# A change to a kernel

A Trainium2 kernel in raw Bass. Each change is traced through the code before it is run; then its result is given, and at the end why.

## The inputs

From the reference program:

~~~python
D_MODEL = 1024
BATCH = 1
SEQ = 512
DEPTH = 2
GRID_W = 64
CTX_LEN = 256
HEAD_DIM = 64
RET_HEADS = 4
RET_W = RET_HEADS * HEAD_DIM
ATT_Q_HEADS = 8
ATT_KV_HEADS = 2
ATT_GROUP = ATT_Q_HEADS // ATT_KV_HEADS
ATT_W = ATT_Q_HEADS * HEAD_DIM
KV_W = ATT_KV_HEADS * HEAD_DIM
CM_GROUPS = 4
CM_CH = 64
CM_W = CM_GROUPS * CM_CH
MIX_W = RET_W + ATT_W + CM_W
IN_SPLITS = (RET_W, RET_W, RET_W, RET_W, ATT_W, KV_W, KV_W, CM_W, CM_W)
IN_W = 4 * RET_W + ATT_W + 2 * KV_W + 2 * CM_W
CHUNK = 128
WINDOW = 128
BLOCK = 128
FFN_HID = -(-8 * D_MODEL // (3 * 256)) * 256
ROPE_BASE = 10000.0
AX_PAIRS = HEAD_DIM // 4
EPS = 1e-6
kernel_name = 'hymba_style_retention_swa_gmlp_dit_trunk'
F32 = jnp.float32
_drawn_inputs = setup_inputs
def setup_inputs(seed: int = 0) -> dict:
    key = jax.random.key(seed)
    ks = jax.random.split(key, 22)
    nrm = lambda k, shape, s: jax.random.normal(k, shape, F32) * s
    base_logit = jnp.log(jnp.exp2(5.0 + jnp.arange(RET_HEADS, dtype=F32)) - 1.0)
    return {
        'x': nrm(ks[0], (BATCH, SEQ, D_MODEL), 1.0),
        'c': nrm(ks[1], (BATCH, D_MODEL), 1.0),
        'ctx': nrm(ks[2], (BATCH, CTX_LEN, D_MODEL), 1.0),
        'c_ctx': nrm(ks[3], (D_MODEL,), 1.0),
        'w_mod': nrm(ks[4], (DEPTH, D_MODEL, 6 * D_MODEL), 0.5 * D_MODEL ** -0.5),
        'b_mod': nrm(ks[5], (DEPTH, 6 * D_MODEL), 0.02),
        'norm1_g': 1.0 + nrm(ks[6], (DEPTH, D_MODEL), 0.02),
        'norm2_g': 1.0 + nrm(ks[7], (DEPTH, D_MODEL), 0.02),
        'w_in': nrm(ks[8], (DEPTH, D_MODEL, IN_W), D_MODEL ** -0.5),
        'ret_decay_f': base_logit + nrm(ks[9], (DEPTH, RET_HEADS), 0.1),
        'ret_decay_b': base_logit + nrm(ks[10], (DEPTH, RET_HEADS), 0.1),
        'ret_norm_g': 1.0 + nrm(ks[11], (DEPTH, RET_W), 0.02),
        'attn_sink': nrm(ks[12], (DEPTH, ATT_Q_HEADS), 0.5),
        'cm_norm_g': 1.0 + nrm(ks[13], (DEPTH, CM_W), 0.02),
        'cm_w_s': nrm(ks[14], (DEPTH, CM_GROUPS, CHUNK, CHUNK), CHUNK ** -0.5),
        'cm_b_s': 1.0 + nrm(ks[15], (DEPTH, CM_GROUPS, CHUNK), 0.1),
        'w_out': nrm(ks[16], (DEPTH, MIX_W, D_MODEL), MIX_W ** -0.5),
        'w_gate': nrm(ks[17], (DEPTH, D_MODEL, FFN_HID), D_MODEL ** -0.5),
        'w_up': nrm(ks[18], (DEPTH, D_MODEL, FFN_HID), D_MODEL ** -0.5),
        'w_down': nrm(ks[19], (DEPTH, FFN_HID, D_MODEL), FFN_HID ** -0.5),
        'final_norm_g': 1.0 + nrm(ks[20], (D_MODEL,), 0.02),
    }
def setup_inputs(seed=0):
    import zlib
    import numpy as np
    out = dict(_drawn_inputs(seed))
    spreads = {}
    factors = {'norm1_g': 6.922,
     'norm2_g': 6.584,
     'ret_norm_g': 8.0,
     'attn_sink': 8.0,
     'cm_norm_g': 8.0,
     'cm_b_s': 3.667,
     'final_norm_g': 2.953}
    for name, (base, spread) in spreads.items():
        noise = np.random.default_rng([zlib.crc32(name.encode()), seed]).standard_normal(out[name].shape)
        drawn = base * np.exp(spread * noise) if base else spread * noise
        out[name] = __import__('jax').numpy.asarray(drawn.astype(out[name].dtype))
    for name, factor in factors.items():
        out[name] = (out[name] * factor).astype(out[name].dtype)
    return out
~~~

## The kernel

This version passes the check below. Parts that the changes do not touch are left out, as marked.

~~~python
from contextlib import ExitStack
import concourse.bass as bass
from concourse import mybir
F32 = mybir.dt.float32
F32R = mybir.dt.float32r
ALU = mybir.AluOpType
ACT = mybir.ActivationFunctionType
AX_X = mybir.AxisListType.X
P = 128
D = 1024
KC = D // P
DEPTH = 2
SX = 512
SC = 256
NT = SX + SC
HD = 64
EPS = 1e-6
SCALE = HD ** -0.5
FFN = 2816
FSTEPS = FFN // 256
IN_W = 2304
MASKED = -1e30
C_RQ, C_RK, C_RV, C_RG, C_AQ, C_AK, C_CU, C_CV = 0, 256, 512, 768, 1024, 1536, 1792, 2048
PANELS = ["rv", "rk", "akav", "rq", "cv", "cu", "aq0", "aq1", "rg"]
# ... lines 25 to 30 stand in the diff
K_ALL = 3458
DIST_W = 896
class Chain:
    def __init__(self, eng, sem):
        self.eng, self.sem, self.n, self.shift = eng, sem, 0, 0
    def then(self, ins):
        ins.then_inc(self.sem, 1)
        self.n += 1
        return ins
    def wait(self):
        self.eng.wait_ge(self.sem, self.n + self.shift)
    def link(self, ins):
        self.then(ins)
        self.wait()
        return ins
def trunk(nc, x, c, ctx_in, c_ctx, w_mod, b_mod, norm1_g, norm2_g, w_in, ret_decay_f, ret_decay_b, ret_norm_g,
          attn_sink, cm_norm_g, cm_w_s, cm_b_s, w_out, w_gate, w_up, w_down, final_norm_g, consts, out):
    stack = ExitStack()
    with stack:
# ... lines 50 to 52 left out
        def sem(name):
            if name not in sems:
                sems[name] = stack.enter_context(nc.semaphore(name))
            return sems[name]
        def overlay(specs, under=()):
            with ExitStack() as phase:
                for name, shape, dt in list(under) + list(specs):
                    t = phase.enter_context(nc.sbuf_tensor(name, shape, dt))
                    made[name] = t
            return [made[s[0]] for s in specs if not s[0].startswith("n")]
        made = {}
        K = sb("consts_sb", [P, K_ALL])
        xT = sb("xT", [P, KC, NT])
        zh = sb("zh", [P, KC, NT], F32R)
        zl = sb("zl", [P, KC, NT], F32R)
        raw = [sb(f"raw{i}", [P, 2048]) for i in range(2)]
        wh = [sb(f"wh{i}", [P, 2, 1024], F32R) for i in range(2)]
        wl = [sb(f"wl{i}", [P, 2, 1024], F32R) for i in range(2)]
        wsT = sb("wsT", [P, DEPTH, 512])
        bsb = sb("bsb", [P, DEPTH, 2, P])
        vcol = sb("vcol", [P, N_ROWS + N_BROWS])
# ... lines 74 to 78 left out
        lg = sb("lg", [P, 16])
        nlg = sb("nlg", [P, 16])
# ... lines 81 to 85 left out
        blk = K[:, K_BLK:K_BLK + P]
        sel = K[0:4, K_SEL:K_SEL + 2]
        dist = K[:, K_DIST:K_DIST + DIST_W]
# ... lines 89 to 100 left out
        overlay(norm_bufs)
        norm_later = tuple(made[n] for n in ("nsq", "nacc", "nrb", "nxz"))
# ... lines 103 to 120 stand in the diff
            ("hh", [P, 2, 2, NT], F32R), ("hl", [P, 2, 2, NT], F32R), ("gs", [P, NT], F32), ("hf", [P, NT], F32),
            ("raw_d", [P, 2048], F32), ("raw_m", [P, 2048], F32), ("wh_d", [P, 2, 1024], F32R),
            ("wl_d", [P, 2, 1024], F32R), ("wh_m", [P, 2, 1024], F32R), ("wl_m", [P, 2, 1024], F32R)])
        fz, = overlay([("fz", [P, KC, SX], F32)], under=[(n + "_f", s, d) for n, s, d in norm_bufs])
        otok, = overlay([("otok", [P, 4, D], F32)],
                        under=[(n + "_g", s, d) for n, s, d in norm_bufs] + [("fz_g", [P, KC, SX], F32)])
        ps = stack.enter_context(nc.psum_tensor("ps", [P, 8, 512], F32))
        def parts(l_or_w):
            return [(0, SX, 0)] + ([(SX, NT, 1)] if l_or_w else [])
# ... lines 130 to 135 left out
        A_IN = [0, NP_IN + 4 + FSTEPS]
        A_OUT = [a + NP_IN for a in A_IN]
        A_GATE = [a + 4 for a in A_OUT]
        N_MODB = 2 * NP_IN
        B_UP = [N_MODB, N_MODB + FSTEPS]
        J_IN, J_FFN = 4, 4 + NP_IN
# ... lines 142 to 148 left out
        def _(sp):
            def startup_panel(q):
                dst = [raw[0], raw[1], raw_s][q % 3]
# ... lines 152 to 161 left out
            rows = 0
            for v, n in ((norm1_g.rearrange("l (k p) -> (l k) p", p=P), 16), (norm2_g.rearrange("l (k p) -> (l k) p", p=P), 16),
                         (final_norm_g.rearrange("(k p) -> k p", p=P), 8), (ret_norm_g.rearrange("l (k p) -> (l k) p", p=P), 4),
                         (cm_norm_g.rearrange("l (k p) -> (l k) p", p=P), 4)):
                sp.dma_start(rows_a[rows:rows + n, :], v).then_inc(sem("ld_small"), 16)
# ... lines 167 to 209 left out
            def load_out(l, p):
                a_free(A_OUT[l] + p)
                dst = raw[0][:, :].rearrange("p (k n) -> p k n", k=KC)
                cols = slice(256 * p, 256 * p + 256)
                sp.dma_start(dst[:, 0:2, :], wout_v[l][:, 0:2, cols]).then_inc(sem(f"ld_out{l}"), 16)
                for part in range(2):
                    rows = w_out[l, 256 + 256 * part:512 + 256 * part, cols].rearrange("(k p) n -> p k n", p=HD)
# ... lines 217 to 248 left out
            for l in range(DEPTH):
# ... lines 250 to 255 left out
                sp.wait_ge(sem("use_a"), 2 * A_GATE[l])
# ... lines 257 to 270 left out
                             otok[:, t, 512 * half:512 * half + 512]).then_inc(sem("stored"), 16)
# ... lines 272 to 277 stand in the diff
                return buf[:, :].rearrange("p (k j n) -> p j k n", k=KC, j=2)[:, h]
# ... lines 279 to 305 left out
            for l in range(DEPTH):
                if l:
                    norm(2, NT)
# ... lines 309 to 314 stand in the diff
                lo_b(B_UP[l], 0)
                lo_b(B_UP[l], 1)
# ... lines 317 to 337 left out
        def _(act):
            ch = Chain(act, sem("act_chain"))
            def copy(dst, src):
                return nc.scalar.activation(dst, src, ACT.Copy)
# ... lines 342 to 345 left out
            def hi_a(a, h, loaded, value, first=False):
# ... lines 347 to 349 left out
                else:
                    act.wait_ge(sem("use_a"), 2 * a + h - 1)
                copy(slot_half(wh[0], h), raw_half(raw[0], h)).then_inc(sem("hiA"), 1)
            def hi_modb(b, h, first=False):
# ... lines 354 to 356 left out
                else:
                    act.wait_ge(sem("use_b"), 2 * b + h - 1)
                copy(wh[1][:, h, :], raw[1][:, 1024 * h:1024 * h + 1024]).then_inc(sem("hiB"), 1)
            def hi_b(l, s, h):
                act.wait_ge(sem(f"ld_up{l}"), 16 * (s + 1))
                act.wait_ge(sem("use_b"), 2 * (B_UP[l] + s) + h - 1)
# ... lines 363 to 419 left out
            for l in range(DEPTH):
# ... lines 421 to 434 left out
                for p, name in enumerate(PANELS):
                    for h in range(2):
                        n = 2 * p + h
                        act.wait_ge(sem("use_a"), 2 * (a0 + p) + h + 1)
# ... lines 439 to 445 left out
                        if is_rope:
                            dst = {"rk": rk[:, h], "rq": rq[:, h], "akav": ak, "aq0": aq[:, h], "aq1": aq[:, 2 + h]}[name]
                            if ctx:
                                copy(dst[:, SX:NT], pc)
                            if rope_n >= 2:
                                act.wait_ge(sem(f"rope_done{l}"), rope_n - 1)
                            copy(rtmp[:, rope_n % 2, :], px).then_inc(sem(f"ev_in{l}"), 1)
                            rope_n += 1
                        else:
                            func = {"cv": ACT.Gelu_apprx_tanh, "cu": ACT.Gelu_apprx_tanh, "rg": ACT.Silu}.get(name, ACT.Copy)
                            dst = {"rv": vT[:, h], "akav": vT[:, 2], "cv": vT[:, h], "cu": cu[:, h], "rg": rg[:, h]}[name]
                            if name == "cv" and h == 0:
                                act.wait_ge(sem(f"vtr_mm{l}"), 3)
                            if ctx:
                                nc.scalar.activation(dst[:, SX:NT], pc, func)
                            nc.scalar.activation(dst[:, 0:SX], px, func).then_inc(sem(f"ev_in{l}"), 1)
                        if l == 0 and h == 0:
                            hi_modb(2 * p + 1, 0)
                            hi_modb(2 * p + 1, 1)
# ... lines 465 to 492 stand in the diff
                    nc.scalar.activation(TC[:, b, :], dist[:, 0:640], ACT.Exp, bias=blg[:, i:i + 1], scale=lg[:, i:i + 1])
                    if h:
# ... lines 495 to 513 stand in the diff
                def softmax(u):
                    i, kv = units[u]
                    wd = len(local(i)) * P + SC
# ... lines 517 to 525 left out
                def after(u):
                    nonlocal g
                    i, kv = units[u]
                    for kk in range(len(local(i)) + 2):
# ... lines 530 to 532 left out
                        copy(pT[:, kk, :], ps[:, 5 + g % 2, :]).then_inc(sem(f"at_pt{l}"), 1)
                        g += 1
                    if kv == 1:
                        act.wait_ge(sem(f"at_o{l}"), u + 1)
# ... lines 537 to 544 stand in the diff
                        a = A_OUT[l] + p + 1
                        if p < 3:
# ... lines 547 to 561 left out
                def chunk(s, h, par):
                    n = 2 * s + h
                    act.wait_ge(sem("use_b"), 2 * (B_UP[l] + s) + h + 1)
                    act.wait_ge(sem(f"ev_h{l}"), n + 1)
                    nc.scalar.activation(gs[:, 0:SX], ps[:, 3 * h, :], ACT.Silu).then_inc(sem(f"gs_rdy{l}"), 1)
                    if l == 0:
                        nc.scalar.activation(gs[:, SX:NT], ps[:, 3 * h + 2, 0:SC], ACT.Silu).then_inc(sem(f"gs_rdy{l}"), 1)
                    return n
                def chunk_hi(s, h, par):
                    n = 2 * s + h
                    act.wait_ge(sem(f"ev_h{l}"), n + 2)
                    copy(hh[:, par, h, 0:W], hf[:, 0:W]).then_inc(sem(f"hh_rdy{l}"), 1)
# ... lines 574 to 608 left out
        def _(dve):
# ... lines 610 to 616 left out
                dve.wait_ge(sem("mod_fin"), J + 1)
                b = vcol[:, bass.ds(N_ROWS + 4 * J, 4)].unsqueeze(2).to_broadcast([P, 4, 2])
                V.tensor_tensor(modcol[:, bass.ds(4 * J, 4), :],
                                ps[:, MODCOLS[0], 256:264].rearrange("p (i s) -> p i s", i=4), b, ALU.add).then_inc(sem("modcol_rdy"), 1)
# ... lines 621 to 629 left out
            def add_square(u, k, W):
                nsq, nacc = (norm_later if u else norm_start)[0:2]
                dve.wait_ge(sem("nsq_rdy"), 8 * u + k + 1)
                if k:
                    dve.wait_ge(sem("nacc_rdy"), 8 * u + k)
                    ins = V.tensor_tensor(nacc[:, 0:W], nacc[:, 0:W], nsq[:, k % 2, 0:W], ALU.add)
# ... lines 636 to 701 left out
            def norm(u, W):
# ... lines 703 to 706 left out
                if u < 4:
                    dve.wait_ge(sem("modcol_rdy"), (J_IN, J_FFN, 24, 24)[u])
# ... lines 709 to 716 left out
                if u == 4:
                    for k in range(KC):
                        V.scalar_tensor_tensor(fz[:, k, :], xT[:, k, 0:SX], vcol[:, R_NF + k:R_NF + k + 1], nrb[:, 0:SX],
                                               ALU.mult, ALU.mult).then_inc(sem("fz_rdy"), 1)
                    return
                sh = 48 * l + KC * (3 if second else 0)
                def lo(k):
                    if k in Z_DVE:
                        dve.wait_ge(sem("nzf_rdy"), 8 * u + k + 1)
                        dve.wait_ge(sem("zh_rdy"), 8 * u + k + 1)
                        V.tensor_tensor(zl[:, k, 0:W], nxz[:, k % 3, 0:W], zh[:, k, 0:W].bitcast(F32), ALU.subtract
                                        ).then_inc(sem("z_dve"), 1)
# ... lines 729 to 745 left out
            for l in range(DEPTH):
                W = NT if l == 0 else SX
                norm(2 * l, NT)
                def lo_modb(b):
                    for h in range(2):
# ... lines 751 to 756 stand in the diff
                for p, name in enumerate(PANELS):
                    for h in range(2):
                        if name in ("rk", "rq", "aq0", "aq1") or (name == "akav" and h == 0):
                            dst = {"rk": rk[:, h], "rq": rq[:, h], "akav": ak, "aq0": aq[:, h], "aq1": aq[:, 2 + h]}[name]
                            dve.wait_ge(sem(f"ev_in{l}"), 2 * p + h + 1)
# ... lines 762 to 765 left out
                            V.tensor_tensor(dst[:, 0:SX], dst[:, 0:SX], shuf[:, :], ALU.add).then_inc(sem(f"rope_done{l}"), 1)
                            rope_n += 1
                            dve.wait_ge(sem(f"rope_done{l}"), rope_n)
                        if l == 0 and 2 * p + h + 1 < N_MODB:
# ... lines 770 to 796 stand in the diff
                    for r in range(2):
                        src = ps[:, 5 + r, :] if s == 0 else ps[:, 7, SC * r:SC * r + SC]
                        dst = cmf[:, e % 2, 0:n]
                        g = vcol[:, R_CN + 2 * l + r:R_CN + 2 * l + r + 1]
                        bias = bsb[:, l, r, :].unsqueeze(1).to_broadcast([P, n // P, P])
                        ch.link(V.scalar_tensor_tensor(dst.rearrange("p (t q) -> p t q", q=P),
                                                       src.rearrange("p (t q) -> p t q", q=P), g, bias, ALU.mult, ALU.add))
                        V.tensor_tensor(dst, dst, cu[:, r, c0:c1], ALU.mult).then_inc(sem(f"cm_f{l}"), 1)
                        dve.wait_ge(sem(f"cm_hi{l}"), e + 1)
                        V.tensor_tensor(zl[:, 6 + r, c0:c1], dst, zh[:, 6 + r, c0:c1].bitcast(F32), ALU.subtract
# ... lines 807 to 817 stand in the diff
                    ch.link(V.tensor_tensor(T[:, b, 384:512], T[:, b, 384:512], eye, ALU.add))
# ... lines 819 to 825 stand in the diff
                    if h < 3:
                        table(h + 1)
                    for c, s in jobs:
                        n = (SX, SC)[s]
                        if s == 0 and c >= 4:
                            tab = TC[:, h % 2, P - P * (c - 4):P - P * (c - 4) + SX]
                        else:
                            off = 384 - P * (c - 4 * s)
                            tab = T[:, h % 2, off:off + n]
                        dve.wait_ge(sem(f"ret_sc{l}"), j + 1)
                        if j >= 3:
                            dve.wait_ge(sem(f"ret_pv{l}"), j - 2)
# ... lines 838 to 862 stand in the diff
                    return list(range(max(i - 1, 0), min(i + 1, 3) + 1)) if i < 4 else []
                def scores(u):
                    i, kv = units[u]
                    nl = P * len(local(i))
# ... lines 867 to 870 left out
                    for c in range(4):
                        hd = 4 * kv + c
                        dve.wait_ge(sem(f"at_sc{l}"), 4 * u + c + 1)
# ... lines 874 to 879 left out
                    V.tensor_tensor(stats[:, u % 2, 8:12], sinkb[:, 8 * l + 4 * kv:8 * l + 4 * kv + 4], stats[:, u % 2, 4:8],
                                    ALU.add).then_inc(sem(f"at_nb{l}"), 1)
                def weights(u):
                    i, kv = units[u]
# ... lines 884 to 891 left out
                def rest(u):
                    i, kv = units[u]
                    if kv:
                        dve.wait_ge(sem(f"at_hi{l}"), u // 2 + 1)
                        q = slice(P * i, P * i + P)
                        V.tensor_tensor(zl[:, 2:6, q], ps[:, 7, :].rearrange("p (c q) -> p c q", c=4),
# ... lines 898 to 906 stand in the diff
                        n = 2 * p + h
                        dve.wait_ge(sem("use_a"), 2 * (A_OUT[l] + p) + h + 1)
                        for c0, c1, s in parts(l == 0):
                            last = V.scalar_tensor_tensor(xT[:, n, c0:c1], ps[:, h + 2 * s, 0:c1 - c0],
# ... lines 911 to 974 left out
        def _(pe):
            MM, TR = nc.tensor.matmul, nc.tensor.transpose
# ... lines 977 to 988 left out
                last.then_inc(sem("mod_fin"), 1)
# ... lines 990 to 998 left out
            for k in range(KC):
                if k >= 2:
                    pe.wait_ge(sem("xt_evac"), k - 1)
                for t in range(6):
                    dst = ps[:, k % 2, P * t:P * t + P] if t < 4 else ps[:, 2 + k % 2, P * (t - 4):P * (t - 4) + P]
# ... lines 1004 to 1024 left out
            def three_pass(wt_h, wt_l, h, dsts, ctx, norm_u=None):
                for k in range(KC):
# ... lines 1027 to 1029 left out
                    for c0, c1, s in parts(ctx):
                        dst = dsts[s]
# ... lines 1032 to 1035 left out
            def panel_half(a, h, ctx, norm_u=None):
                pe.wait_ge(sem("loA"), 2 * a + h + 1)
                three_pass(wh[0], wl[0], h, (ps[:, h, :], ps[:, h + 2, 0:SC]), ctx, norm_u).then_inc(sem("use_a"), 1)
            for l in range(DEPTH):
# ... lines 1040 to 1042 left out
                def in_step(p, ctx, first=False):
                    for h in range(2):
                        if not first:
                            pe.wait_ge(sem(f"ev_in{l}"), 2 * p + h - 1)
                        panel_half(A_IN[l] + p, h, ctx, 2 * l if first and h == 0 else None)
                        if l == 0:
                            if h == 0 and not first:
                                mod_finish(J_IN + p - 1)
                            b = 2 * p + h
                            for hh_ in range(2):
                                pe.wait_ge(sem("lo_modb"), 2 * b + hh_ + 1)
                                last = mod_half(2 * h + hh_, wh[1][:, hh_, :], wl[1][:, hh_, :])
                                last.then_inc(sem("use_b"), 1)
# ... lines 1056 to 1067 stand in the diff
                    last.then_inc(sem(f"vtr_mm{l}"), 1)
# ... lines 1069 to 1081 stand in the diff
                            for g2 in range(2):
                                cols = (0, SC * r)[s] + P * t
                                last = MM(ps[64 * g2:64 * g2 + 64, (5 + r, 7)[s], cols:cols + P],
                                          cvt[:, 4 * s + t, P * r + HD * g2:P * r + HD * g2 + HD],
                                          wsT[:, l, P * (2 * r + g2):P * (2 * r + g2) + P], start=True, stop=True)
                last.then_inc(sem("cm_mm"), 1)
# ... lines 1088 to 1094 stand in the diff
                    q = slice(0, SX) if s == 0 else slice(SX, NT)
                    if j >= 3:
# ... lines 1097 to 1099 left out
                def value(j):
                    h, c, s = jobs[j]
                    b = 64 * (h % 2)
                    n = (SX, SC)[s]
# ... lines 1104 to 1109 stand in the diff
                    last.then_inc(sem(f"ret_pv{l}"), 1)
                for j in range(len(jobs)):
                    score(j)
                    if j >= 2:
# ... lines 1114 to 1147 stand in the diff
                    i, kv = units[u]
                    chunks = local(i) + [4, 5]
# ... lines 1150 to 1160 left out
                    for kk, tile in enumerate(chunks):
                        pe.wait_ge(sem(f"at_pt{l}"), g0 + kk + 1)
                        last = MM(ps[64 * kv:64 * kv + 64, 7, :], vtok[:, tile, 256 + HD * kv:256 + HD * kv + HD], pT[:, kk, :],
                                  start=(kk == 0), stop=(kk == len(chunks) - 1))
# ... lines 1165 to 1174 stand in the diff
                            pe.wait_ge(sem(f"ev_out{l}"), 2 * p + h - 1)
                        panel_half(A_OUT[l] + p, h, l == 0)
# ... lines 1177 to 1186 left out
                def down(s, par):
# ... lines 1188 to 1190 left out
                    for n in range(KC):
                        w = slice(P * n, P * n + P)
                        for c0, c1, sc in parts(l == 0):
# ... lines 1194 to 1197 left out
                            dst = ps[:, (0, 6)[n % 2], :] if sc == 0 else ps[:, (2, 7)[n % 2], 0:SC]
# ... lines 1199 to 1203 left out
                def ffn_step(s, par, first=False):
# ... lines 1205 to 1209 left out
                    for h in range(2):
                        pe.wait_ge(sem("loA"), 2 * a + h + 1)
# ... lines 1212 to 1214 left out
                        last.then_inc(sem("use_a"), 1)
# ... lines 1216 to 1219 left out
                            pe.wait_ge(sem("modcol_rdy"), J_FFN + s)
                        last = three_pass(wh[1], wl[1], h, (ps[:, 3 * h + 1, :], ps[:, 3 * h + 2, SC:2 * SC]), l == 0)
                        last.then_inc(sem("use_b"), 1)
# ... lines 1223 to 1290 left out
~~~

## The check

Each version is built for the chip and then run in the instruction-level simulator with its race detector on. The run must end, and the outputs must be finite and agree with the reference within bounds. A version can fail by a data race, a semaphore race, a deadlock, NaN or inf, wrong values, a read of memory that it has not written, or a refusal by the build. The simulator fills memory that was never written with NaN and refuses most reads of bytes that still belong to an earlier tile.

## Change 1, to the kernel above

~~~diff
--- before.py
+++ after.py
@@ -25,6 +25,7 @@
 PANEL_COL = {"rv": C_RV, "rk": C_RK, "akav": C_AK, "rq": C_RQ, "cv": C_CV, "cu": C_CU, "rg": C_RG}
 NP_IN = len(PANELS)
 NP_CTX = 3
+V_AT, CV_AT = 3, 6
 R_N1, R_N2, R_NF, R_RN, R_CN, N_ROWS = 0, 16, 32, 40, 44, 48
 N_BROWS = DEPTH * 48
 K_EYE, K_ONES, K_BLK, K_SEL, K_MASK, K_MASK3, K_DIST, K_RC, K_RS = 0, 128, 256, 384, 386, 1026, 1538, 2434, 2946
@@ -103,18 +104,22 @@
         Z_DVE = (0, 4)
         Z_POOL = tuple(k for k in range(KC) if k not in Z_DVE)
         attn_base = [("aq", [P, 4, NT], F32), ("ak", [P, NT], F32), ("vtok", [P, 6, 384], F32)]
-        mix_base = attn_base + [("rq", [P, 2, NT], F32), ("rk", [P, 2, NT], F32), ("rg", [P, 2, NT], F32),
-                                ("cu", [P, 2, NT], F32)]
+        attn_base += [("rg", [P, 2, NT], F32)]
+        mix_base = attn_base + [("rq", [P, 2, NT], F32), ("rk", [P, 2, NT], F32), ("cu", [P, 2, NT], F32)]
         mixers = mix_base + [("cvt", [P, 6, 256], F32), ("vT", [P, 3, NT], F32), ("rtmp", [P, 2, SX], F32),
                              ("shuf", [P, SX], F32), ("cmst", [P, 2, 24], F32)]
-        aq, ak, vtok, rq, rk, rg, cu, cvt, vT, rtmp, shuf, cmst = overlay(mixers)
+        aq, ak, vtok, rg, rq, rk, cu, cvt, vT, rtmp, shuf, cmst = overlay(mixers)
         cmf = rtmp
         cmsq = vT[:, 0:2, :].rearrange("p a (t n) -> p (a t) n", n=256)
         T, TC, TD, Pm, osb = overlay([
             ("T", [P, 2, DIST_W], F32), ("TC", [P, 2, 640], F32), ("TD", [P, 640], F32), ("Pm", [P, 3, SX], F32),
             ("osb", [P, 2, NT], F32)],
             under=[(n + "_r", s, d) for n, s, d in mix_base])
-        oc, gsq = T[:, 0, 0:NT], T[:, 1, 0:NT]
+        gn = Pm[:, :, :].rearrange("p a n -> p (a n)").rearrange("p (a n) -> p a n", a=2)
+        oc, gsq = gn[:, 0, :], gn[:, 1, :]
+        aqh, aql = zh[:, 2:6, :], zl[:, 2:6, :]
+        akh, akl = (t[1][:, :, :].rearrange("p h n -> p (h n)")[:, 0:2 * NT].rearrange("p (g n) -> p g n", g=2)
+                    for t in (wh, wl))
         s_at, pT = overlay([("s_at", [P, 2, 4, 640], F32), ("pT", [P, 5, SX], F32)],
                            under=[(n + "_a", s, d) for n, s, d in attn_base])
         hh, hl, gs, hf, raw_d, raw_m, wh_d, wl_d, wh_m, wl_m = overlay([
@@ -272,6 +277,7 @@
             sp.wait_ge(sem("stored"), 16 * 8)
         @block.gpsimd
         def _(pool):
+            ch = Chain(pool, sem("pool_chain"))
             def lo(dst, src, hi, done):
                 nc.gpsimd.tensor_tensor(dst, src, hi.bitcast(F32), ALU.subtract).then_inc(sem(done), 1)
             def raw_half(buf, h):
@@ -309,6 +315,20 @@
                     with pool.Fori(A_IN[l] + 1, A_OUT[l] + 1) as a:
                         lo_a(a, 0)
                         lo_a(a, 1)
+                pool.wait_ge(sem("loA"), 2 * A_OUT[l] + 2)
+                for kv in range(2):
+                    pool.wait_ge(sem(f"qk_hi{l}"), kv + 1)
+                    rows, rest = slice(HD * kv, HD * kv + HD), slice(HD - HD * kv, P - HD * kv)
+                    zeros = blk[rest, HD * kv:HD * kv + HD].unsqueeze(1).to_broadcast([HD, NT // HD, HD])
+                    for t in (akh, akl):
+                        ch.link(nc.gpsimd.tensor_tensor(t[rest, kv, :].rearrange("p (a n) -> p a n", n=HD), zeros, zeros,
+                                                        ALU.subtract))
+                    lo(akl[rows, kv, :], ak[rows, :], akh[rows, kv, :], f"qk_lo{l}")
+                    pool.wait_ge(sem(f"qk_lo{l}"), kv + 1)
+                for q in range(4):
+                    W = NT if l == 0 else SX
+                    pool.wait_ge(sem(f"qk_hi{l}"), 3 + q)
+                    lo(aql[:, q, 0:W], aq[:, q, 0:W], aqh[:, q, 0:W], f"qk_lo{l}")
                 with pool.Fori(A_OUT[l] + 1, A_GATE[l] + 1) as a:
                     lo_a(a, 0)
                     lo_a(a, 1)
@@ -465,28 +485,24 @@
                         if l == 0 and h == 1 and p + 1 < NP_IN:
                             hi_modb(2 * p + 2, 0)
                             hi_modb(2 * p + 2, 1)
-                    if p == NP_CTX - 1:
+                        if p == NP_IN - 1 and h == 0:
+                            act.wait_ge(sem("cm_var"), l + 1)
+                            nc.scalar.activation(cmst[:, 1, 0:4 * (W // P)], cmst[:, 1, 0:4 * (W // P)], ACT.Sqrt
+                                                 ).then_inc(sem("cm_std"), 1)
+                    if p == V_AT:
                         for v in range(3):
                             act.wait_ge(sem(f"vtr_mm{l}"), v + 1)
                             cols = slice(P * v, P * v + P)
                             copy(vtok[:, 4:6, cols], ps[:, 7, 0:SC].rearrange("p (t n) -> p t n", t=2))
                             copy(vtok[:, 0:4, cols], ps[:, 5 + v % 2, :].rearrange("p (t n) -> p t n", t=4)).then_inc(sem(f"vtr_ev{l}"), 1)
-                for v in range(2):
-                    act.wait_ge(sem(f"vtr_mm{l}"), 4 + v)
-                    cols = slice(P * v, P * v + P)
-                    if l == 0:
-                        copy(cvt[:, 4:6, cols], ps[:, 7, 0:SC].rearrange("p (t n) -> p t n", t=2))
-                    copy(cvt[:, 0:4, cols], ps[:, 5 + v % 2, :].rearrange("p (t n) -> p t n", t=4)).then_inc(sem(f"vtr_ev{l}"), 1)
-                nt = W // P
-                act.wait_ge(sem("cm_var"), l + 1)
-                nc.scalar.activation(cmst[:, 1, 0:4 * nt], cmst[:, 1, 0:4 * nt], ACT.Sqrt).then_inc(sem("cm_std"), 1)
-                e = 0
-                for c0, c1, s in parts(l == 0):
-                    for r in range(2):
-                        act.wait_ge(sem(f"cm_f{l}"), e + 1)
-                        copy(zh[:, 6 + r, c0:c1], cmf[:, e % 2, 0:c1 - c0]).then_inc(sem(f"cm_hi{l}"), 1)
-                        e += 1
-                for h in range(4):
+                    if p == CV_AT:
+                        for v in range(2):
+                            act.wait_ge(sem(f"vtr_mm{l}"), 4 + v)
+                            cols = slice(P * v, P * v + P)
+                            if l == 0:
+                                copy(cvt[:, 4:6, cols], ps[:, 7, 0:SC].rearrange("p (t n) -> p t n", t=2))
+                            copy(cvt[:, 0:4, cols], ps[:, 5 + v % 2, :].rearrange("p (t n) -> p t n", t=4)).then_inc(sem(f"vtr_ev{l}"), 1)
+                def tables(h):
                     act.wait_ge(sem(f"T_arg{l}"), h + 1)
                     i, b = l * 4 + h, h % 2
                     nc.scalar.activation(T[:, b, :], T[:, b, :], ACT.Exp)
@@ -495,19 +511,44 @@
                         act.wait_ge(sem(f"T_done{l}"), h)
                     nc.scalar.activation(TD[:, :], dist[:, 0:640], ACT.Exp, bias=blg[:, 8 + i:9 + i],
                                          scale=nlg[:, 8 + i:9 + i]).then_inc(sem(f"T_exp{l}"), 1)
+                tables(0)
+                e = 0
+                for c0, c1, s in parts(l == 0):
+                    for r in range(2):
+                        act.wait_ge(sem(f"cm_f{l}"), e + 1)
+                        copy(zh[:, 6 + r, c0:c1], cmf[:, e % 2, 0:c1 - c0]).then_inc(sem(f"cm_hi{l}"), 1)
+                        e += 1
+                for h in range(4):
+                    if h:
+                        tables(h)
+                    else:
+                        act.wait_ge(sem("use_a"), 2 * A_OUT[l])
+                        act.wait_ge(sem("use_b"), 2 * B_UP[l])
+                        act.wait_ge(sem(f"rope_done{l}"), 9)
+                        for kv in range(2):
+                            rows = slice(HD * kv, HD * kv + HD)
+                            copy(akh[rows, kv, :], ak[rows, :]).then_inc(sem(f"qk_hi{l}"), 1)
+                        for q in range(4):
+                            copy(aqh[:, q, 0:W], aq[:, q, 0:W]).then_inc(sem(f"qk_hi{l}"), 1)
                     if h % 2:
                         r = h // 2
                         act.wait_ge(sem(f"ret_pv{l}"), (r + 1) * (16 if l == 0 else 12))
                         if l == 0:
                             copy(osb[:, r, SX:NT], ps[:, 6, 0:SC])
                         copy(osb[:, r, 0:SX], ps[:, 5, :]).then_inc(sem(f"osb_rdy{l}"), 1)
-                for r in range(2):
-                    act.wait_ge(sem(f"oc_rdy{l}"), r + 1)
-                    nc.scalar.activation(gsq[:, 0:W], oc[:, 0:W], ACT.Square).then_inc(sem(f"gsq_rdy{l}"), 1)
-                    act.wait_ge(sem(f"gvar_rdy{l}"), r + 1)
-                    nc.scalar.activation(gsq[:, 0:W], gsq[:, 0:W], ACT.Sqrt).then_inc(sem(f"gstd_rdy{l}"), 1)
-                    act.wait_ge(sem(f"ret_f{l}"), r + 1)
-                    copy(zh[:, r, 0:W], oc[:, 0:W]).then_inc(sem(f"ret_hi{l}"), 1)
+                gn_jobs = [(r, c0, c1) for r in range(2) for c0, c1, s in parts(l == 0)]
+                def gn_square(j):
+                    if j < len(gn_jobs):
+                        n = gn_jobs[j][2] - gn_jobs[j][1]
+                        act.wait_ge(sem(f"oc_rdy{l}"), j + 1)
+                        nc.scalar.activation(gsq[:, 0:n], oc[:, 0:n], ACT.Square).then_inc(sem(f"gsq_rdy{l}"), 1)
+                def gn_root(j):
+                    if j < len(gn_jobs):
+                        r, c0, c1 = gn_jobs[j]
+                        act.wait_ge(sem(f"gvar_rdy{l}"), j + 1)
+                        nc.scalar.activation(gsq[:, 0:c1 - c0], gsq[:, 0:c1 - c0], ACT.Sqrt).then_inc(sem(f"gstd_rdy{l}"), 1)
+                        act.wait_ge(sem(f"ret_f{l}"), j + 1)
+                        copy(zh[:, r, c0:c1], oc[:, 0:c1 - c0]).then_inc(sem(f"ret_hi{l}"), 1)
                 blocks = list(range(4)) + ([4, 5] if l == 0 else [])
                 units = [(i, kv) for i in blocks for kv in range(2)]
                 g = 0
@@ -537,8 +578,10 @@
                         copy(zh[:, 2:6, P * i:P * i + P], ps[:, 7, :].rearrange("p (c q) -> p c q", c=4)).then_inc(sem(f"at_hi{l}"), 1)
                 for u in range(len(units)):
                     softmax(u)
+                    gn_square(u)
                     if u:
                         after(u - 1)
+                    gn_root(u)
                 after(len(units) - 1)
                 for p in range(4):
                     for h in range(2):
@@ -751,6 +794,26 @@
                         dve.wait_ge(sem("hiB"), 2 * b + h + 1)
                         V.tensor_tensor(wl[1][:, h, :], raw[1][:, 1024 * h:1024 * h + 1024], wh[1][:, h, :].bitcast(F32),
                                         ALU.subtract).then_inc(sem("lo_modb"), 1)
+                nt = W // P
+                G = 4 * nt
+                cv = cvt[:, 0:nt, :].rearrange("p t (g d) -> p (t g) d", d=HD)
+                sq = cmsq[:, 0:nt, :].rearrange("p t (g d) -> p (t g) d", d=HD)
+                def wide(i):
+                    return cmst[:, i, 0:G].unsqueeze(2).to_broadcast([P, G, HD])
+                def gate_norm(stage):
+                    if stage == 0:
+                        dve.wait_ge(sem(f"vtr_ev{l}"), 5)
+                        ch.link(V.tensor_reduce(cmst[:, 0, 0:G], cv, AX_X, ALU.add))
+                        ch.link(V.tensor_scalar(cmst[:, 0, 0:G], cmst[:, 0, 0:G], 1.0 / HD, None, ALU.mult))
+                        ch.link(V.tensor_tensor(cv, cv, wide(0), ALU.subtract))
+                    elif stage == 1:
+                        ch.link(V.tensor_tensor(sq, cv, cv, ALU.mult))
+                        ch.link(V.tensor_reduce(cmst[:, 1, 0:G], sq, AX_X, ALU.add))
+                        V.tensor_scalar(cmst[:, 1, 0:G], cmst[:, 1, 0:G], 1.0 / HD, EPS, ALU.mult, ALU.add).then_inc(sem("cm_var"), 1)
+                    elif stage == 3:
+                        dve.wait_ge(sem("cm_std"), l + 1)
+                        ch.link(V.reciprocal(cmst[:, 1, 0:G], cmst[:, 1, 0:G]))
+                        V.tensor_tensor(cv, cv, wide(1), ALU.mult).then_inc(sem("cm_vn"), 1)
                 if l == 0:
                     lo_modb(0)
                 rope_n = 0
@@ -770,27 +833,19 @@
                             lo_modb(2 * p + h + 1)
                         if l == 0 and h == 0 and p:
                             mod_add(J_IN + p - 1)
+                        if p > CV_AT:
+                            gate_norm(2 * (p - CV_AT - 1) + h)
                     if l == 0:
                         mod_copy("use_b", 4 * p + 4)
                 if l == 0:
                     mod_add(J_IN + NP_IN - 1)
-                nt = W // P
-                G = 4 * nt
-                dve.wait_ge(sem(f"vtr_ev{l}"), 5)
-                cv = cvt[:, 0:nt, :].rearrange("p t (g d) -> p (t g) d", d=HD)
-                sq = cmsq[:, 0:nt, :].rearrange("p t (g d) -> p (t g) d", d=HD)
-                def wide(i):
-                    return cmst[:, i, 0:G].unsqueeze(2).to_broadcast([P, G, HD])
-                ch.link(V.tensor_reduce(cmst[:, 0, 0:G], cv, AX_X, ALU.add))
-                ch.link(V.tensor_scalar(cmst[:, 0, 0:G], cmst[:, 0, 0:G], 1.0 / HD, None, ALU.mult))
-                ch.link(V.tensor_tensor(cv, cv, wide(0), ALU.subtract))
-                ch.link(V.tensor_tensor(sq, cv, cv, ALU.mult))
-                ch.link(V.tensor_reduce(cmst[:, 1, 0:G], sq, AX_X, ALU.add))
-                V.tensor_scalar(cmst[:, 1, 0:G], cmst[:, 1, 0:G], 1.0 / HD, EPS, ALU.mult, ALU.add).then_inc(sem("cm_var"), 1)
-                dve.wait_ge(sem("cm_std"), l + 1)
-                ch.link(V.reciprocal(cmst[:, 1, 0:G], cmst[:, 1, 0:G]))
-                V.tensor_tensor(cv, cv, wide(1), ALU.mult).then_inc(sem("cm_vn"), 1)
+                def table(h):
+                    i, b = l * 4 + h, h % 2
+                    ch.link(V.tensor_scalar(T[:, b, :], dist, lg[:, i:i + 1], None, ALU.mult))
+                    V.scalar_tensor_tensor(T[:, b, :], dist, nlg[:, 8 + i:9 + i], T[:, b, :], ALU.mult, ALU.min
+                                           ).then_inc(sem(f"T_arg{l}"), 1)
                 dve.wait_ge(sem("cm_mm"), l + 1)
+                table(0)
                 e = 0
                 for c0, c1, s in parts(l == 0):
                     n = c1 - c0
@@ -807,11 +862,6 @@
                                         ).then_inc(sem(f"cm_lo{l}"), 1)
                         e += 1
                         dve.wait_ge(sem(f"cm_lo{l}"), e)
-                def table(h):
-                    i, b = l * 4 + h, h % 2
-                    ch.link(V.tensor_scalar(T[:, b, :], dist, lg[:, i:i + 1], None, ALU.mult))
-                    V.scalar_tensor_tensor(T[:, b, :], dist, nlg[:, 8 + i:9 + i], T[:, b, :], ALU.mult, ALU.min
-                                           ).then_inc(sem(f"T_arg{l}"), 1)
                 def table_end(h):
                     b = h % 2
                     dve.wait_ge(sem(f"T_exp{l}"), h + 1)
@@ -819,7 +869,6 @@
                     V.tensor_tensor(TC[:, b, :], TC[:, b, :], TD[:, :], ALU.add).then_inc(sem(f"T_done{l}"), 1)
                     dve.wait_ge(sem(f"T_done{l}"), h + 1)
                 jobs = [(c, 0) for c in range(6)] + ([(c, 1) for c in (4, 5)] if l == 0 else [])
-                table(0)
                 j = 0
                 for h in range(4):
                     table_end(h)
@@ -838,25 +887,33 @@
                         V.scalar_tensor_tensor(Pm[:, j % 3, 0:n], ps[:, j % 3, 0:n], SCALE, tab, ALU.mult, ALU.mult
                                                ).then_inc(sem(f"ret_p{l}"), 1)
                         j += 1
-                for r in range(2):
-                    dve.wait_ge(sem(f"gmean_mm{l}"), r + 1)
-                    for c0, c1, s in parts(l == 0):
-                        last = V.tensor_tensor(oc[:, c0:c1], osb[:, r, c0:c1], ps[:, (7, 4)[s], 0:c1 - c0], ALU.subtract)
-                    last.then_inc(sem(f"oc_rdy{l}"), 1)
-                    dve.wait_ge(sem(f"gvar_mm{l}"), r + 1)
-                    for c0, c1, s in parts(l == 0):
-                        last = V.tensor_scalar(gsq[:, c0:c1], ps[:, (7, 4)[s], 0:c1 - c0], EPS, None, ALU.add)
-                    last.then_inc(sem(f"gvar_rdy{l}"), 1)
-                    dve.wait_ge(sem(f"gstd_rdy{l}"), r + 1)
-                    ch.link(V.reciprocal(gsq[:, 0:W], gsq[:, 0:W]))
-                    ch.link(V.tensor_tensor(oc[:, 0:W], oc[:, 0:W], gsq[:, 0:W], ALU.mult))
-                    g = vcol[:, R_RN + 2 * l + r:R_RN + 2 * l + r + 1]
-                    V.scalar_tensor_tensor(oc[:, 0:W], oc[:, 0:W], g, rg[:, r, 0:W], ALU.mult, ALU.mult
-                                           ).then_inc(sem(f"ret_f{l}"), 1)
-                    dve.wait_ge(sem(f"ret_hi{l}"), r + 1)
-                    V.tensor_tensor(zl[:, r, 0:W], oc[:, 0:W], zh[:, r, 0:W].bitcast(F32), ALU.subtract
-                                    ).then_inc(sem(f"ret_lo{l}"), 1)
-                    dve.wait_ge(sem(f"ret_lo{l}"), r + 1)
+                gn_jobs = [(r, c0, c1) for r in range(2) for c0, c1, s in parts(l == 0)]
+                def gn_centre(j):
+                    if j < len(gn_jobs):
+                        r, c0, c1 = gn_jobs[j]
+                        dve.wait_ge(sem(f"gmean_mm{l}"), j + 1)
+                        V.tensor_tensor(oc[:, 0:c1 - c0], osb[:, r, c0:c1], ps[:, 4, 0:c1 - c0], ALU.subtract
+                                        ).then_inc(sem(f"oc_rdy{l}"), 1)
+                def gn_scale(j):
+                    if j < len(gn_jobs):
+                        r, c0, c1 = gn_jobs[j]
+                        n = c1 - c0
+                        dve.wait_ge(sem(f"gvar_mm{l}"), j + 1)
+                        V.tensor_scalar(gsq[:, 0:n], ps[:, 4, 0:n], EPS, None, ALU.add).then_inc(sem(f"gvar_rdy{l}"), 1)
+                        dve.wait_ge(sem(f"gstd_rdy{l}"), j + 1)
+                        ch.link(V.reciprocal(gsq[:, 0:n], gsq[:, 0:n]))
+                        ch.link(V.tensor_tensor(oc[:, 0:n], oc[:, 0:n], gsq[:, 0:n], ALU.mult))
+                        g = vcol[:, R_RN + 2 * l + r:R_RN + 2 * l + r + 1]
+                        V.scalar_tensor_tensor(oc[:, 0:n], oc[:, 0:n], g, rg[:, r, c0:c1], ALU.mult, ALU.mult
+                                               ).then_inc(sem(f"ret_f{l}"), 1)
+                def gn_lo(j):
+                    if 0 <= j < len(gn_jobs):
+                        r, c0, c1 = gn_jobs[j]
+                        dve.wait_ge(sem(f"ret_f{l}"), j + 1)
+                        dve.wait_ge(sem(f"ret_hi{l}"), j + 1)
+                        V.tensor_tensor(zl[:, r, c0:c1], oc[:, 0:c1 - c0], zh[:, r, c0:c1].bitcast(F32), ALU.subtract
+                                        ).then_inc(sem(f"ret_lo{l}"), 1)
+                        dve.wait_ge(sem(f"ret_lo{l}"), j + 1)
                 blocks = list(range(4)) + ([4, 5] if l == 0 else [])
                 units = [(i, kv) for i in blocks for kv in range(2)]
                 def local(i):
@@ -898,9 +955,12 @@
                                         zh[:, 2:6, q].bitcast(F32), ALU.subtract).then_inc(sem(f"at_lo{l}"), 1)
                 for u in range(len(units)):
                     scores(u)
+                    gn_lo(u - 1)
+                    gn_centre(u)
                     weights(u)
                     if u:
                         rest(u - 1)
+                    gn_scale(u)
                 rest(len(units) - 1)
                 for p in range(4):
                     for h in range(2):
@@ -1056,12 +1116,13 @@
                 in_step(0, True, first=True)
                 with pe.Fori(1, NP_CTX) as p:
                     in_step(p, True)
+                in_step(NP_CTX, l == 0)
                 def to_tokens(v, slot, ctx, order):
                     pe.wait_ge(sem(f"ev_in{l}"), order)
                     if v:
                         pe.wait_ge(sem(f"vtr_ev{l}"), v)
                     if l == 0:
-                        pe.wait_ge(sem("modcol_rdy"), J_IN + (NP_CTX - 1 if v < 3 else NP_IN))
+                        pe.wait_ge(sem("modcol_rdy"), J_IN + (V_AT if v < 3 else CV_AT))
                     for t in range(6 if ctx else 4):
                         dst = ps[:, 5 + (v % 3) % 2, P * t:P * t + P] if t < 4 else ps[:, 7, P * (t - 4):P * (t - 4) + P]
                         last = TR(dst, vT[:, slot, P * t:P * t + P], eye)
@@ -1069,13 +1130,18 @@
                 for v in range(3):
                     to_tokens(v, v, True, 6)
                 pe.wait_ge(sem(f"vtr_ev{l}"), 3)
-                with pe.Fori(NP_CTX, NP_IN) as p:
+                with pe.Fori(V_AT + 1, CV_AT + 1) as p:
+                    in_step(p, l == 0)
+                for v in range(2):
+                    to_tokens(3 + v, v, l == 0, 10)
+                pe.wait_ge(sem(f"vtr_ev{l}"), 5)
+                with pe.Fori(CV_AT + 1, NP_IN) as p:
                     in_step(p, l == 0)
                 if l == 0:
                     mod_finish(J_IN + NP_IN - 1)
-                for v in range(2):
-                    to_tokens(3 + v, v, l == 0, 18)
                 pe.wait_ge(sem("cm_vn"), l + 1)
+                if l == 0:
+                    pe.wait_ge(sem("modcol_rdy"), J_IN + NP_IN)
                 for s in range(2 if l == 0 else 1):
                     for r in range(2):
                         for t in range((4, 2)[s]):
@@ -1088,7 +1154,7 @@
                 jobs = [(h, c, s) for h in range(4) for c, s in
                         [(c, 0) for c in range(6)] + ([(c, 1) for c in (4, 5)] if l == 0 else [])]
                 pe.wait_ge(sem(f"rope_done{l}"), 9)
-                pe.wait_ge(sem(f"cm_lo{l}"), 4 if l == 0 else 2)
+                pe.wait_ge(sem(f"ev_in{l}"), 2 * NP_IN)
                 def score(j):
                     h, c, s = jobs[j]
                     b, r = 64 * (h % 2), h // 2
@@ -1104,6 +1170,8 @@
                     first = c == (0, 4)[s]
                     if h == 2 and first and s == 0:
                         pe.wait_ge(sem(f"osb_rdy{l}"), 1)
+                    if j == 0:
+                        pe.wait_ge(sem(f"cm_lo{l}"), 4 if l == 0 else 2)
                     pe.wait_ge(sem(f"ret_p{l}"), j + 1)
                     last = MM(ps[b:b + 64, 5 + s, 0:n], vtok[:, c, HD * h:HD * h + HD], Pm[:, j % 3, 0:n],
                               start=first, stop=(c == 5))
@@ -1114,34 +1182,41 @@
                         value(j - 2)
                 value(len(jobs) - 2)
                 value(len(jobs) - 1)
-                for r in range(2):
-                    pe.wait_ge(sem(f"osb_rdy{l}"), r + 1)
-                    if r:
-                        pe.wait_ge(sem(f"gvar_rdy{l}"), r)
-                    for c0, c1, s in parts(l == 0):
-                        last = MM(ps[:, (7, 4)[s], 0:c1 - c0], blk, osb[:, r, c0:c1], start=True, stop=True)
-                    last.then_inc(sem(f"gmean_mm{l}"), 1)
-                    pe.wait_ge(sem(f"gsq_rdy{l}"), r + 1)
-                    for c0, c1, s in parts(l == 0):
-                        last = MM(ps[:, (7, 4)[s], 0:c1 - c0], blk, gsq[:, c0:c1], start=True, stop=True)
-                    last.then_inc(sem(f"gvar_mm{l}"), 1)
+                gn_jobs = [(r, c0, c1) for r in range(2) for c0, c1, s in parts(l == 0)]
+                def gn_mean(j):
+                    if j < len(gn_jobs):
+                        r, c0, c1 = gn_jobs[j]
+                        pe.wait_ge(sem(f"osb_rdy{l}"), r + 1)
+                        if j:
+                            pe.wait_ge(sem(f"gvar_rdy{l}"), j)
+                        MM(ps[:, 4, 0:c1 - c0], blk, osb[:, r, c0:c1], start=True, stop=True).then_inc(sem(f"gmean_mm{l}"), 1)
+                def gn_var(j):
+                    if j < len(gn_jobs):
+                        n = gn_jobs[j][2] - gn_jobs[j][1]
+                        pe.wait_ge(sem(f"gsq_rdy{l}"), j + 1)
+                        MM(ps[:, 4, 0:n], blk, gsq[:, 0:n], start=True, stop=True).then_inc(sem(f"gvar_mm{l}"), 1)
                 blocks = list(range(4)) + ([4, 5] if l == 0 else [])
                 units = [(i, kv) for i in blocks for kv in range(2)]
-                pe.wait_ge(sem(f"ret_lo{l}"), 2)
+                pe.wait_ge(sem(f"osb_rdy{l}"), 2)
+                pe.wait_ge(sem(f"qk_lo{l}"), 6)
                 def local(i):
                     return list(range(max(i - 1, 0), min(i + 1, 3) + 1)) if i < 4 else []
                 def scores(u):
                     i, kv = units[u]
-                    b = 64 * kv
                     loc = local(i)
                     nl = P * len(loc)
                     for c in range(4):
                         if 4 * u + c >= 2:
                             pe.wait_ge(sem(f"at_max{l}"), 4 * u + c - 1)
-                        q = aq[b:b + 64, c, P * i:P * i + P]
+                        blk_q = slice(P * i, P * i + P)
+                        areas = [(ps[:, 2 * (c % 2) + 1, 0:SC], slice(SX, NT))]
                         if loc:
-                            MM(ps[:, 2 * (c % 2), SX - nl:SX], q, ak[b:b + 64, P * loc[0]:P * loc[0] + nl], start=True, stop=True)
-                        MM(ps[:, 2 * (c % 2) + 1, 0:SC], q, ak[b:b + 64, SX:NT], start=True, stop=True).then_inc(sem(f"at_sc{l}"), 1)
+                            areas.insert(0, (ps[:, 2 * (c % 2), SX - nl:SX], slice(P * loc[0], P * loc[0] + nl)))
+                        for dst, keys in areas:
+                            MM(dst, aqh[:, c, blk_q], akh[:, kv, keys], start=True, stop=False)
+                            MM(dst, aqh[:, c, blk_q], akl[:, kv, keys], start=False, stop=False)
+                            last = MM(dst, aql[:, c, blk_q], akh[:, kv, keys], start=False, stop=True)
+                        last.then_inc(sem(f"at_sc{l}"), 1)
                 g = 0
                 def values(u):
                     nonlocal g
@@ -1165,10 +1240,13 @@
                     last.then_inc(sem(f"at_o{l}"), 1)
                 for u in range(len(units)):
                     scores(u)
+                    gn_mean(u)
                     if u:
                         values(u - 1)
+                    gn_var(u)
                 values(len(units) - 1)
                 pe.wait_ge(sem(f"at_lo{l}"), len(blocks))
+                pe.wait_ge(sem(f"ret_lo{l}"), len(gn_jobs))
                 def out_step(p, first=False):
                     for h in range(2):
                         if not first:
~~~

### Trace

1. Hunks in order.
- H1: constants V_AT=3, CV_AT=6.
- H2: `rg` moves into `attn_base`; `oc`, `gsq` move from T to Pm; `aqh/aql` alias `zh/zl[:, 2:6]`; `akh/akl` alias `wh[1]/wl[1]` as [P,2,768].
- H3: `pool_chain`.
- H4: Pool zeroes the `rest` rows of akh/akl and writes akl, aql; `loA`, `qk_hi`, `qk_lo`.
- H5: ACT Sqrt of cmst moves to p=8,h=0; vtok copies to p=3; cvt copies to p=6; `tables(h)` defined.
- H6: `tables(0)` before the `cm_hi` copies; akh/aqh copies; `gn_square`, `gn_root`.
- H7: gn calls inside the ACT unit loop.
- H8, H9: DVE `gate_norm` stages 0..3 at p=7,8; `table(0)` right after the `cm_mm` wait.
- H10, H11: old definition and call of `table` removed.
- H12, H13: DVE `gn_centre/gn_scale/gn_lo` on bank 4, inside the unit loop.
- H14, H15: PE panel loop split around `to_tokens`; `modcol_rdy` values.
- H16, H17: PE wait on `cm_lo` moves from before scores to `value(0)`; `ev_in` 18 added.
- H18, H19: PE `gn_mean/gn_var` on bank 4; three-pass scores; `osb_rdy` 2, `qk_lo` 6, `ret_lo`.

2. Layout per partition in bytes, as `overlay` lists the buffers in order. aq 0..12288, ak ..15360, vtok ..24576, rg ..30720 (end of attn_base), rq ..36864, rk ..43008, cu ..49152 (end of mix_base). Mixers: cvt 49152..55296, vT ..64512, rtmp ..68608, shuf ..70656, cmst ..70848. Retention: T 49152..56320, TC ..61440, TD ..64000, Pm ..70144, osb 70144..76288. Attention: s_at 30720..51200, pT 51200..61440. The attention overlay grows by 6144 and ends below osb's end, so the peak is unchanged.

3. Do oc/gsq/osb/rg survive attention? Pm starts at 64000 and osb at 70144, both above pT's end 61440; rg lies under s_at. gn is 1536 elements, split into two of 768. Closed by the addresses.

4. Early `table(0)` and `tables(0)`. T[:,0] is 49152..52736, inside cvt. DVE writes it after `dve.wait_ge(sem("cm_mm"), l + 1)`, the last PE reader of cvt. TC and TD lie over vT/cmsq (56320..64000): ACT writes them after `T_arg` 1, which follows `cm_mm`, `cm_vn` and the linked `sq` reduce. T[:,1] is first written by `table(1)`, later. Pm over cmf is written by DVE after its own `cm_lo` waits. No overlap remains unordered.

5. `modcol_rdy`. In `in_step(p)`, h=0 calls `mod_finish(J_IN+p-1)`, and `mod_add` waits `mod_fin` J+1, so after `in_step(3)` the count reaches J_IN+3=7, the new wait. After `in_step(6)`: J_IN+6=10. After `mod_finish(J_IN+8)`: 13 = J_IN+NP_IN. DVE runs `mod_add(J_IN+p-1)` at h=0 of panel p, needing only `ev_in` 2p+1. No cycle. MODCOLS and the banks of `mod_half` are in lines left out.

6. Transposes. ACT at p=3, after h=1, waits `vtr_mm` 1..3; PE issues them after `in_step(3)` and waits `vtr_ev` 3 before panel 4. cv (p=4,h=0) waits `vtr_mm` 3 before overwriting vT. At p=6, PE waits `ev_in` 10 (panels 0..4 done, so cv is in vT[:,0:2]) and `vtr_ev` v; v=3 uses bank 5, v=4 bank 6, matching ACT's `5 + v % 2`. The `hi_modb(2p+2)` copies are issued inside the h loop, before ACT blocks. Counts agree.

7. `gate_norm`. Stage = 2(p-7)+h: 0,1 at p=7 (aq1), 2,3 at p=8 (rg). Stage 0 waits `vtr_ev` 5. `sq` overwrites vT[:,0:2] after that, when the transposes have been evacuated. ACT at p=8,h=0 waits `cm_var`; DVE stage 1 needs `ev_in` 16 and `lo_modb(16)`, whose `hi_modb(16)` ACT issued at p=7,h=1. `lo_modb(17)` at p=8,h=0 needs `hi_modb(17)`, issued just before the `cm_var` wait. The stages are chained by `ch.link` and by `cm_var`→`cm_std`. No deadlock here.

8. Removed `cm_lo` wait before scores. Scores write `ps[:, j % 3]`, banks 0..2, freed by `ev_in` 18. cm results sit in banks 5,6,7; `value` writes banks 5,6, and `value(0)` now waits `cm_lo` 4 or 2. Bank 7 is next written in attention, later still. Closed by the `j == 0` wait.

9. aqh/aql over zh/zl[2:6]. ACT waits `use_a` 2*A_OUT[l], all in-panel matmuls finished. Later `after(u)` writes `zh[:, 2:6, block i]` after `at_o` u+1 with kv=1; `values(u)` is a later matmul than `scores(u)` of the same block, and the Trainium skill, TensorE page, states matmuls complete in program order. Later scores read other column blocks. DVE's zl write waits `at_hi`. Ordered.

10. akh/akl over wh[1]/wl[1]. ACT waits `use_b` 2*B_UP[l]: 36 for l=0, 2*(18+11)=58 for l=1, the last reads of both. Pool inherits that through `qk_hi`. kv=0: rows 0:64, rest 64:128, zeros = `blk[64:128, 0:64]`; x−x gives 0 for finite constants. kv=1: rows 64:128, rest 0:64. All 128 rows of both kv slices are written, over 768 columns. `qk_hi` counts 2+4, `qk_lo` 2+4, and all come from one engine each; PE waits 6, with Pool's own waits linking the first two and the zero writes. The four aql increments all count toward 6. Reuse by `hi_b` waits `use_b` 2b+h−1, already met; where those calls sit on ACT is left out. Pool's `lo_b(B_UP[l], 0)` follows the Fori over out panels, which need `use_a` of out panel 0, after attention.

11. Pool order. `loA` 2*A_OUT[l]+2 is the count after the first Fori ends at a=A_OUT[l]. Pool then waits `qk_hi`, which ACT gives after `cm_hi`; nothing before it needs more of Pool than that `loA` count. For l=1 aq columns 512..768 are not copied and blocks 0..3 never read them. Pool operands are all SBUF; both inputs and output share partitions.

12. Score matmuls. lhsT aqh [128,128] F32R, rhs akh F32R with the other head's rows zero, so K=128 equals the old K=64 product. N ≤ 384. Each area has `start=True` first and its own bank (2(c%2) or +1). The two areas of one c never share a bank.

13. gn pipeline, job j in unit u=j (4 jobs for l=0, 2 for l=1). PE mean(j) waits `gvar_rdy` j, the DVE read of bank 4. DVE centre(j) follows `gn_lo(j-1)` with its `ret_lo` wait, so oc is free of ACT's copy. ACT square(j) waits `oc_rdy`; gsq's last readers precede `ret_f`. var(j) waits `gsq_rdy`, which implies centre finished reading bank 4. Cycle test at u=1: PE scores(1), mean(1), values(0), var(1); DVE scores(1), lo(0), centre(1), weights(1), rest(0), scale(1); ACT softmax(1), square(1), after(0), root(1). values(0) needs weights(0) and after(0); after(0) follows square(1), needing mean(1), issued earlier. root(0) needs scale(0), needing var(0), before scores(1). Each wait points backward. Whether attention's left-out lines use bank 4 is not shown; printed uses are banks 0..3, 5, 6, 7.

14. Removed `ret_lo` 2 before attention. s_at covers rq, rk, cu and T up to 51200. DVE writes it after `at_sc`, behind PE's `osb_rdy` 2, which follows `ret_pv` 32/24 and all scores and `ret_p`. pT over T/TC: ACT writes after that same chain. Banks 5,6 are freed by `osb_rdy` 2; the l=0 bank-6 copy precedes the signalling copy as before. The out projection waits `ret_lo` len(gn_jobs).

15. Weighing. No printed line yields a fault. The riskiest new accesses are akh/akl over wh[1]/wl[1], closed by `act.wait_ge(sem("use_b"), 2 * B_UP[l])` and `pe.wait_ge(sem(f"qk_lo{l}"), 6)`, and bank 4, closed by `gvar_rdy`. A residual race in left-out lines is possible; the forecast is a pass.

Verdict before the run: it passes the check (chance of passing: 62 in 100).

### Result

The version passed the check.

## Why change 1 passed

A near version failed with a data race:

~~~text
PsumBankConflict: PSUM bank conflict (core 0): PE WRITE(ps) and the earlier DVE READ(ps) both use PSUM bank 7, partitions 0-31, and nothing orders them: the earlier instruction is DVE instruction #182 and engine PE is only synchronized with DVE instructions through #181.
Prior Instruction I-2709 : DVE TensorTensor wait:S[mod_fin]>=13 out=[dt.float32@modcol_set+96:[[192, 128], [1, 8]]] in=[dt.float32@ps_set+3840:[[4096, 128], [1, 8]], dt.float32@vcol_set+96:[[144, 128], [1, 4], [0, 2]]] op=AluOpType.add  update:S[modcol_rdy]++1
[cut]
~~~

From that version to this one:

~~~diff
--- before.py
+++ after.py
@@ -278,4 +278,5 @@
         @block.gpsimd
         def _(pool):
+            ch = Chain(pool, sem("pool_chain"))
             def lo(dst, src, hi, done):
                 nc.gpsimd.tensor_tensor(dst, src, hi.bitcast(F32), ALU.subtract).then_inc(sem(done), 1)
@@ -315,4 +316,5 @@
                         lo_a(a, 0)
                         lo_a(a, 1)
+                pool.wait_ge(sem("loA"), 2 * A_OUT[l] + 2)
                 for kv in range(2):
                     pool.wait_ge(sem(f"qk_hi{l}"), kv + 1)
@@ -320,6 +322,8 @@
                     zeros = blk[rest, HD * kv:HD * kv + HD].unsqueeze(1).to_broadcast([HD, NT // HD, HD])
                     for t in (akh, akl):
-                        nc.gpsimd.tensor_tensor(t[rest, kv, :].rearrange("p (a n) -> p a n", n=HD), zeros, zeros, ALU.subtract)
+                        ch.link(nc.gpsimd.tensor_tensor(t[rest, kv, :].rearrange("p (a n) -> p a n", n=HD), zeros, zeros,
+                                                        ALU.subtract))
                     lo(akl[rows, kv, :], ak[rows, :], akh[rows, kv, :], f"qk_lo{l}")
+                    pool.wait_ge(sem(f"qk_lo{l}"), kv + 1)
                 for q in range(4):
                     W = NT if l == 0 else SX
@@ -1137,4 +1141,6 @@
                     mod_finish(J_IN + NP_IN - 1)
                 pe.wait_ge(sem("cm_vn"), l + 1)
+                if l == 0:
+                    pe.wait_ge(sem("modcol_rdy"), J_IN + NP_IN)
                 for s in range(2 if l == 0 else 1):
                     for r in range(2):
@@ -1149,4 +1155,5 @@
                         [(c, 0) for c in range(6)] + ([(c, 1) for c in (4, 5)] if l == 0 else [])]
                 pe.wait_ge(sem(f"rope_done{l}"), 9)
+                pe.wait_ge(sem(f"ev_in{l}"), 2 * NP_IN)
                 def score(j):
                     h, c, s = jobs[j]
~~~

The fragile place is PSUM bank 7 in layer 0. The last `mod_add` before the cm matmuls, J = `J_IN + NP_IN - 1` = 12, is the message's I-2709: it waits `mod_fin`>=13, writes modcol at 8·12 = 96 and reads ps at 3840 = 7·512 + 256, so `MODCOLS[0]` is 7. The message is cut before the PE write; in the printed order the first PE write to bank 7 after `mod_finish(J_IN + NP_IN - 1)` is a cm matmul with s=1, which targets bank `(5 + r, 7)[s]` = 7.

Before the change two things ordered this pair: `to_tokens` waited `modcol_rdy` `J_IN + NP_IN` = 13, and `cm_vn` came after that `mod_add` on DVE. The change lowers the first to `J_IN + CV_AT` = 10 and moves `cm_vn` into panel 8, ahead of `mod_add(12)`. Both protections go. The line that keeps it right is `pe.wait_ge(sem("modcol_rdy"), J_IN + NP_IN)` before the cm matmuls; the increment rides on the read itself. The near version lacks this line.

The rule comes from the Trainium skill, PSUM page, and the message agrees: two engines on one bank and quadrant need a semaphore between them, even on disjoint columns. With r=1 the matmuls also overwrite columns 256:264 themselves. Removing that line alone: not run. The simulator pass settles nothing about the chip.

The trace in hindsight. The steps never named the sharpest risk. Step 5 counted 13 = `J_IN + NP_IN` correctly but tested the wait only for a cycle, and step 15 ranked other accesses first. The message settles part of step 5's open point: `MODCOLS[0]` is bank 7; the banks of `mod_half` stay unprinted. Steps 8, 10 and 13 closed their risks as far as the printed lines go.

False in step 5: "needing only `ev_in` 2p+1". `mod_add(J)` waits `mod_fin` J+1, and `lo_modb(2p+1)` before it waits `hiB` 4p+3 and 4p+4.

Steps 10 (place of `hi_b`), 13 (bank 4 in attention) and 14 (writers of s_at) rested on left-out lines; the pass shows no race there in the simulator. Step 14 closed the bank-6 copy on "as before".

To carry over. When a change moves a PE block earlier and lowers its wait value, or moves a signalling DVE instruction earlier, list the later PE writes that relied on the old wait. Check each PSUM bank they write against the last DVE or ACT read of that bank.
